# A change to a kernel

A Trainium2 kernel in raw Bass for eight cores. Each change is traced through the code before it is run; then its result is given, and at the end why.

## The inputs

From the reference program:

~~~python
D_MODEL = 1024
BATCH = 32
SEQ = 2048
DEPTH = 1
EPS = 1e-6
NEG = -1e30
D_FF = 2816
MLA_HEADS = 8
Q_LORA = 256
KV_LORA = 128
QK_NOPE = 64
QK_ROPE = 32
V_HEAD = 64
ROPE_THETA = 10000.0
Q_BLOCK = 128
SWA_HEADS = 8
SWA_KV_HEADS = 2
SWA_HEAD_DIM = 64
WINDOW = 128
REL_BUCKETS = 32
REL_MAX_DIST = 128
MLA_OUT = MLA_HEADS * V_HEAD
SWA_OUT = SWA_HEADS * SWA_HEAD_DIM
D_MIX = MLA_OUT + SWA_OUT
IN_WIDTHS = (Q_LORA, KV_LORA + QK_ROPE, SWA_HEADS * SWA_HEAD_DIM,
             SWA_KV_HEADS * SWA_HEAD_DIM, SWA_KV_HEADS * SWA_HEAD_DIM)
D_IN = sum(IN_WIDTHS)
IN_SPLITS = tuple(int(s) for s in np.cumsum(IN_WIDTHS)[:-1])
kernel_name = "hymba_mla_swa_macaron_t5"
def setup_inputs(seed: int = 0) -> dict:
    key = jax.random.key(seed)
    ks = iter(jax.random.split(key, 32))
    L = DEPTH
    def w(shape, fan_in):
        return jax.random.normal(next(ks), shape, jnp.float32) * fan_in ** -0.5
    def gain(shape):
        return 1.0 + 0.02 * jax.random.normal(next(ks), shape, jnp.float32)
    return {
        "x": jax.random.normal(next(ks), (BATCH, SEQ, D_MODEL), jnp.float32),
        "g_ffn1": gain((L, D_MODEL)),
        "w_ffn1_gate": w((L, D_MODEL, D_FF), D_MODEL),
        "w_ffn1_up": w((L, D_MODEL, D_FF), D_MODEL),
        "w_ffn1_down": w((L, D_FF, D_MODEL), D_FF),
        "g_mix": gain((L, D_MODEL)),
        "w_in": w((L, D_MODEL, D_IN), D_MODEL),
        "g_q_a": gain((L, Q_LORA)),
        "w_q_b": w((L, Q_LORA, MLA_HEADS * (QK_NOPE + QK_ROPE)), Q_LORA),
        "g_kv_a": gain((L, KV_LORA)),
        "w_kv_b": w((L, KV_LORA, MLA_HEADS * (QK_NOPE + V_HEAD)), KV_LORA),
        "attn_sinks": 0.5 * jax.random.normal(next(ks), (L, SWA_HEADS), jnp.float32),
        "rel_bias": 0.5 * jax.random.normal(next(ks), (REL_BUCKETS, SWA_HEADS), jnp.float32),
        "g_out_mla": gain((L, MLA_OUT)),
        "g_out_swa": gain((L, SWA_OUT)),
        "w_o": w((L, D_MIX, D_MODEL), D_MIX),
        "g_ffn2": gain((L, D_MODEL)),
        "w_ffn2_gate": w((L, D_MODEL, D_FF), D_MODEL),
        "w_ffn2_up": w((L, D_MODEL, D_FF), D_MODEL),
        "w_ffn2_down": w((L, D_FF, D_MODEL), D_FF),
        "g_final": gain((D_MODEL,)),
    }
~~~

## The kernel

This version passes the check below. Parts that the changes do not touch are left out, as marked.

~~~python
import contextlib
import math
import numpy as np
import concourse.bass as bass
import concourse.mybir as mybir
from concourse.bass_utils import run_bass_kernel_spmd
F32 = mybir.dt.float32
BF16 = mybir.dt.bfloat16
I32 = mybir.dt.int32
AF = mybir.ActivationFunctionType
ALU = mybir.AluOpType
D = 1024
S = 2048
DFF = 2816
NFC = DFF // 128
HFC = NFC // 2
T = 512
NTI = S // T
EPS = 1e-6
NEG = -30000.0
SC_MLA = 96.0 ** -0.5
SC_SWA = 0.125
GU = 2048
DN = HFC * 128
CW = 2048
NAB = 5
NC = 3
NPT = 8
PEG = 2
RSQ_MAGIC = 1597463007.0
EVICT, MIX, FFN, BG = -1, 0, 1, 2
# ... lines 32 to 46 left out
LAT = {"pe": 200.0, "act": 80.0, "dve": 80.0, "pool": 120.0, "sp": 0.0}
QUEUES = ("pe", "act", "dve", "pool", "sp")
DMA_RATE = 310.0
DMA_FIXED = 1700.0
PE_MARGIN = 350.0
class Plan:
    def __init__(self, nc, es):
        self.nc = nc
        self.es = es
        self.ops = []
        self.last_w = {}
        self.readers = {}
        self.last_dma = {}
    def add(self, eng, reads, writes, fn, cost, prio, sem=None, nbytes=0):
        o = Op(len(self.ops), eng, fn, cost, prio, sem, nbytes)
        deps = o.deps
        for k in reads:
            w = self.last_w.get(k)
            if w is not None:
                deps[w.num] = w
        for k in writes:
            w = self.last_w.get(k)
            if w is not None:
                deps[w.num] = w
            for r in self.readers.get(k, {}).values():
                deps[r.num] = r
        if sem is not None:
            p = self.last_dma.get(sem)
            if p is not None:
                deps[p.num] = p
            self.last_dma[sem] = o
        for k in reads:
            self.readers.setdefault(k, {})[o.num] = o
        for k in writes:
            self.last_w[k] = o
            self.readers[k] = {}
        self.ops.append(o)
        return o
    def dma(self, q, sem, reads, writes, out, in_, nbytes, prio):
        nc = self.nc
        eng = {"sp": nc.sync, "pool": nc.gpsimd, "act": nc.scalar}[q]
        return self.add(q, reads, writes, lambda: eng.dma_start(out=out, in_=in_), 60.0, prio, sem, nbytes)
    def order(self):
# ... lines 90 to 94 left out
        wait = {q: [] for q in QUEUES}
# ... lines 96 to 101 left out
        while len(out) < total:
# ... lines 103 to 115 left out
            end = free[q] + LAT[q]
            if pick.sem is not None:
                begin = max(free[q], dma_free)
                dma_free = begin + pick.nbytes / DMA_RATE
                end = dma_free + DMA_FIXED
            out.append(pick)
            for s in pick.succ:
                r = end + (PE_MARGIN if s.eng == "pe" and s.prio == MIX and q != "pe" else 0.0)
                if r > s.ready:
                    s.ready = r
# ... lines 126 to 130 left out
    def emit(self):
        nc = self.nc
        engs = {"pe": nc.tensor, "act": nc.scalar, "dve": nc.vector, "pool": nc.gpsimd, "sp": nc.sync}
        sems = {}
        count = {}
        for e in ("pe", "act", "dve", "pool"):
            sems[e] = self.es.enter_context(nc.semaphore("sem_" + e))
            count[e] = 0
        seen = {e: {} for e in engs}
        for o in self.order():
            need = {}
            for d in o.deps.values():
                name, val = d.tok
                if name == "pe" and o.eng == "pe":
                    continue
                if need.get(name, 0) < val:
                    need[name] = val
            if o.eng == "pool" and count["pool"]:
                need["pool"] = count["pool"]
            for name, val in need.items():
                if seen[o.eng].get(name, 0) < val:
                    engs[o.eng].wait_ge(sems[name], val)
                    seen[o.eng][name] = val
            inst = o.fn()
            if o.sem is None:
                name, step = o.eng, 1
            else:
                name, step = "d_" + o.sem, 16
                if name not in sems:
                    sems[name] = self.es.enter_context(nc.semaphore(name))
                    count[name] = 0
            count[name] += step
            inst.then_inc(sems[name], step)
            o.tok = (name, count[name])
        return sems, count
def mm_ns(n):
    return max(29.0, n / 2.4 + 2.5)
def dve_ns(n):
    return (n + 151) / 0.96
def act_ns(n):
    return 180.0 + n * 0.833
def build_program(NSEQ, debug=False):
    nc = bass.Bass("TRN2", target_bir_lowering=False, dynamic_dma_scratch_size=1024)
    def din(name, shape, dt=F32):
        return nc.dram_tensor(name, list(shape), dt, kind="ExternalInput").ap()
    def dscr(name, shape, dt=BF16):
        return nc.dram_tensor(name, list(shape), dt, kind="Internal").ap()
    NT = NSEQ * NTI
    xT = din("xT", [NSEQ, D, S])
    outT = nc.dram_tensor("outT", [NSEQ, D, S], F32, kind="ExternalOutput").ap()
    wgu_in = [din("wgu1", [NFC, 128, GU]), din("wgu2", [NFC, 128, GU])]
    wd_in = [din("wd1", [16, 128, DN]), din("wd2", [16, 128, DN])]
    wc_in = din("wc", [11, 128, CW])
# ... lines 184 to 187 left out
    rope_in = din("rope", [NTI, 128, 2 * T])
    wgu_s = [dscr("wgu1s", [NFC, 128, GU]), dscr("wgu2s", [NFC, 128, GU])]
    wd_s = [dscr("wd1s", [16, 128, DN]), dscr("wd2s", [16, 128, DN])]
    wc_s = dscr("wcs", [11, 128, CW])
    h_s = dscr("hs", [3, 128, 8 * T], F32)
    with contextlib.ExitStack() as es:
        es.enter_context(nc.allow_low_precision("bf16 matmul operands, fp32 accumulation"))
        pl = Plan(nc, es)
        zero_reg = nc.gpsimd.to_reg(0.0)
        def sb(name, shape, dt):
            return es.enter_context(nc.sbuf_tensor("sb_" + name, list(shape), dt))
# ... lines 199 to 204 left out
        onesK = sb("onesK", [128, 2], BF16)
        hA = sb("hA", [128, 8, T], F32)
        hB = sb("hB", [128, 8, T], F32)
        KT = sb("KT", [128, 8, S], BF16)
        VA = sb("VA", [128, 16, 8, 65], BF16)
        KZ = sb("KZ", [128, 2, 8 * 128], BF16)
        VS = sb("VS", [128, 8, 2, 65], BF16)
        uf = sb("uf", [128, 8, T], BF16)
        umb = [sb(f"um{i}", [128, NPT, T], BF16) for i in range(2)]
        act = sb("act", [128, NFC, T], BF16)
        th = sb("th", [128, 2, T], F32)
        QT = sb("QT", [128, 8, T], BF16)
        QS = sb("QS", [128, 4, T], BF16)
# ... lines 218 to 221 left out
        ckvn = sb("ckvn", [128, T], BF16)
        slotG = [sb(f"slotG{i}", [128, GU], BF16) for i in range(NAB)]
        slotC = [sb(f"slotC{i}", [128, CW], BF16) for i in range(NC)]
        sqF = sb("sqF", [128, 2, T], BF16)
        sqM = sb("sqM", [128, 2, T], BF16)
        sqX = sb("sqX", [128, 1, T], BF16)
        yF = sb("yF", [128, T], F32)
        yN = sb("yN", [128, T], F32)
        yM = sb("yM", [128, T], F32)
        t1 = om[:, 0, :]
        t2 = om[:, 1, :]
# ... lines 233 to 242 left out
        PS = [es.enter_context(nc.psum_tensor(f"ps{i}", [128, 512], F32)) for i in range(8)]
        def P(b):
            return ("P", b)
        def pe(reads, writes, fn, ns, prio):
            return pl.add("pe", reads, writes, fn, ns, prio)
        def dve(reads, writes, fn, prio, n=T):
            return pl.add("dve", reads, writes, fn, dve_ns(n), prio)
        def actop(reads, writes, fn, prio, n=T):
            return pl.add("act", reads, writes, fn, act_ns(n), prio)
        def pool(reads, writes, fn, prio, ns=640.0):
            return pl.add("pool", reads, writes, fn, ns, prio)
        pl.dma("act", "k0", [], [("gains",)], gains[:], gains_in, 22000, MIX)
        pl.dma("act", "k1", [], [("identf",)], KT[:, 7, 1024:1280].bitcast(F32), cst_in, 1 << 16, MIX)
        dve([("identf",)], [("ident",)] + [("KTn", 7, 2)],
            lambda: nc.vector.tensor_copy(out=ident[:], in_=KT[:, 7, 1024:1280].bitcast(F32)), MIX, 128)
        def late_constants(after):
            pl.dma("act", "k2", after, [("esink",)], esink[:], sinks_in.partition_broadcast(128), 4000, FFN)
            pl.dma("act", "k3", after, [("bias",)], bias[:].rearrange("p w h q -> p (w h q)"), bias_in, 1 << 20, FFN)
            actop([("esink",)], [("esink",)],
                  lambda: nc.scalar.activation(out=esink[:], in_=esink[:], func=AF.Exp), FFN, 8)
            pool([], [("VS", 0), ("VS", 1)], lambda: nc.gpsimd.memset(VS[:], 1.0), BG, 2000)
            pool([], [("KZ", 0), ("KZ", 1)], lambda: nc.gpsimd.memset(KZ[:], 0.0), BG, 2500)
            pool([], [("VA", kb) for kb in range(16)], lambda: nc.gpsimd.memset(VA[:], 1.0), BG, 9000)
        for key, tile, val in (("onesD", onesD, 1.0 / 1024), ("onesQ", onesQ, 1.0 / 256), ("onesK", onesK, 1.0 / 128)):
            dve([], [(key,)], lambda tile=tile, val=val: nc.vector.memset(tile[:], val), MIX, 128)
        STG = {}
# ... lines 269 to 271 left out
        def stage_keys(i):
            hd = range(4 * (i % 2), 4 * (i % 2) + 4)
            tis = (2 * (i // 2), 2 * (i // 2) + 1)
            return [(nm, h, ti) for nm in ("KTn", "KTpe", "KTx") for h in hd for ti in tis]
        class Ring:
            def __init__(self, name, slots):
                self.name = name
                self.slots = slots
                self.items = []
                self.made = 0
                self.used = 0
                self.casts = 0
            def want(self, src, dst, n, key, first, stages, gcol=None):
                self.items.append((src, dst, n, key, first, stages, gcol))
            def ahead(self, most=10 ** 9):
                while self.made < min(len(self.items), self.used + len(self.slots), most):
                    src, dst, n, key, first, stages, gcol = self.items[self.made]
                    s = self.made % len(self.slots)
                    slot = self.slots[s]
                    skey = (self.name, s)
                    if first:
                        stg = stages[self.casts % len(stages)]
                        buf = STG[stg]
                        self.casts += 1
                        w = n // 4
                        view = buf[:, :, 0:w]
                        pl.dma("sp", f"stg{stg}", [], stage_keys(stg),
                               view, src.rearrange("p (h t) -> p h t", h=4), n * 512, FFN)
                        o4 = slot[:, 0:n].rearrange("p (h t) -> p h t", h=4)
                        if gcol is not None:
                            for kc in range(8):
                                o1, i1 = o4[:, kc // 2, kc % 2 * 256:kc % 2 * 256 + 256], view[:, kc // 2, kc % 2 * 256:kc % 2 * 256 + 256]
                                actop(stage_keys(stg) + [("gains",)], [skey],
                                      lambda o1=o1, i1=i1, kc=kc, gcol=gcol: nc.scalar.activation(
                                          out=o1, in_=i1, func=AF.Copy, scale=gains[:, gcol + kc:gcol + kc + 1]),
                                      FFN, 256)
                        elif self.casts % 2:
                            pl.add("dve", stage_keys(stg), [skey],
                                   lambda o4=o4, view=view: nc.vector.tensor_copy(out=o4, in_=view),
                                   dve_ns(n / 2), FFN)
                        else:
                            pl.add("act", stage_keys(stg), [skey],
                                   lambda o4=o4, view=view: nc.scalar.copy(out=o4, in_=view), act_ns(n), FFN)
                        pl.dma("sp", f"st{self.name}{s}", [skey], [("scr",) + key], dst, slot[:, 0:n], n * 256, BG)
                    else:
                        pl.dma("sp", f"{self.name}{s}", [("scr",) + key], [skey], slot[:, 0:n], dst, n * 256, FFN)
                    self.made += 1
            def get(self, n):
                self.ahead()
                s = self.used % len(self.slots)
                return self.slots[s][:, 0:n], (self.name, s)
            def release(self):
                self.used += 1
                self.ahead()
        RG = Ring("G", slotG)
        RC = Ring("C", slotC)
        ST_ALL = [0, 1, 2, 3]
        ST_KT = [2, 3]
        DORDER = [(0, 0), (0, 1), (1, 0), (1, 1)] + [(hf, dc) for dc in range(2, 8) for hf in range(2)]
        def want_gu(f, g, first, st):
            RG.want(wgu_in[f][g], wgu_s[f][g], GU, ("gu", f, g), first, st)
        def want_d(f, i, first, st):
            RG.want(wd_in[f][i], wd_s[f][i], DN, ("wd", f, i), first, st)
        def want_pair():
            for hf in range(2):
                for g in range(HFC):
                    want_gu(0, hf * HFC + g, True, ST_ALL)
                for dc in range(8):
                    want_d(0, hf * 8 + dc, True, ST_ALL)
            for dc in range(8):
                want_d(0, 8 + dc, False, ST_ALL)
        def want_ffn(n, f):
            for g in range(NFC):
                want_gu(f, g, f == 1 and n == 0, ST_KT)
            for hf, dc in DORDER:
                want_d(f, hf * 8 + dc, f == 1 and n == 0, ST_KT)
        want_pair()
        for n in range(NT):
            if n >= 1:
                want_ffn(n - 1, 1)
            if n + 2 < NT:
                want_ffn(n + 2, 0)
        want_ffn(NT - 1, 1)
        CN = [2048, 1536, 2048, 2048, 2048, 2048, 1024, 2048, 2048, 2048, 2048]
        for n in range(NT):
            for i in range(11):
                RC.want(wc_in[i][:, 0:CN[i]], wc_s[i][:, 0:CN[i]], CN[i], ("c", i), n == 0, ST_KT, 35 if i >= 7 else None)
        AK = [("A", c) for c in range(8)]
        BK = [("B", c) for c in range(8)]
        UF = [("uf", c) for c in range(8)]
        def load_x(n, h=hB, hk=BK, prio=MIX):
            si, ti = divmod(n, NTI)
            src = xT[si, :, ti * T:(ti + 1) * T].rearrange("(kc p) t -> p kc t", p=128)
            for q in range(4):
                w = 2
                pl.dma("sp", f"x{hk[0][0]}{q}", [], hk[q * w:(q + 1) * w], h[:, q * w:(q + 1) * w, :],
                       src[:, q * w:(q + 1) * w, :], w << 18, prio)
        def rsqrt(bank, y, ykey, i, prio):
            b = [P(bank)]
            v, r, q = nv[:, i, 0:4], nv[:, i, 4:8], nv[:, i, 8:12]
            vk, rk, qk, hk = [("nv", i)], [("nr", i)], [("nq", i)], [("hl", i)]
            dve(b, vk, lambda: nc.vector.tensor_scalar(out=v, in0=PS[bank][:, 0:4], scalar1=EPS, scalar2=None,
                                                       op0=ALU.add), prio, 2)
            dve(vk, rk, lambda: nc.vector.tensor_scalar(
                out=r.bitcast(I32), in0=v.bitcast(I32), scalar1=-0.5, scalar2=RSQ_MAGIC, op0=ALU.mult,
                op1=ALU.add), prio, 2)
            for _ in range(2):
                dve(rk, qk, lambda: nc.vector.tensor_tensor(out=q, in0=r, in1=r, op=ALU.mult), prio, 2)
                dve(qk + vk, qk, lambda: nc.vector.scalar_tensor_tensor(
                    out=q, in0=q, scalar=-0.5, in1=v, op0=ALU.mult, op1=ALU.mult), prio, 2)
                dve(qk + rk, rk, lambda: nc.vector.scalar_tensor_tensor(
                    out=r, in0=q, scalar=1.5, in1=r, op0=ALU.add, op1=ALU.mult), prio, 2)
            hi, lo = hl[:, i, 0:4], hl[:, i, 4:8]
            dve(rk, hk, lambda: nc.vector.tensor_copy(out=hi, in_=r), prio, 2)
            dve(rk + hk, hk, lambda: nc.vector.tensor_tensor(out=lo, in0=r, in1=hi, op=ALU.subtract), prio, 2)
            def spread():
                inst = None
                for j in range(4):
                    for part in (hi, lo):
                        inst = nc.tensor.matmul(PS[bank][:, j * 128:(j + 1) * 128],
                                                lhsT=part[:, j:j + 1].to_broadcast([128, 128]), rhs=ident[:],
                                                start=(j == 0 and part is hi), stop=(part is lo),
                                                skip_group_check=True)
                return inst
            pe(hk + [("ident",)], b, spread, 8 * mm_ns(128), prio)
            actop(b, [ykey], lambda: nc.scalar.copy(out=y[:], in_=PS[bank][:]), prio)
        def token_means(bank, sq, s, ones, first, last):
            inst = None
            for j in range(4):
                inst = nc.tensor.matmul(PS[bank][:, j:j + 1], lhsT=sq[:, s, j * 128:(j + 1) * 128], rhs=ones[:, 0:1],
                                        start=(first and j == 0), stop=last, skip_group_check=True)
            return inst
        def square_stat(h, hkey, c, bank, sq, sqn, prio, last, first=None):
            s = c % sq.shape[1]
            actop([hkey], [(sqn, s)],
                  lambda: nc.scalar.activation(out=sq[:, s, :], in_=h[:, c, :], func=AF.Square), prio)
            return lambda: pe([(sqn, s), ("onesD",)], [P(bank)],
                              lambda: token_means(bank, sq, s, onesD, c == 0 if first is None else first, last), 4 * mm_ns(1), prio)
        def make_u(u, uname, h, hname, y, ykey, gcol, prio):
            for c in range(8):
                dve([(hname, c), ykey, ("gains",)], [(uname, c)],
                    lambda c=c: nc.vector.scalar_tensor_tensor(
                        out=u[:, c, :], in0=h[:, c, :], scalar=gains[:, gcol + c:gcol + c + 1], in1=y[:],
                        op0=ALU.mult, op1=ALU.mult), prio, T + 50)
        fr = [0]
        def next_f(m):
            b = fr[0] % m
            fr[0] += 1
            return b
        ACK = [("act", g) for g in range(NFC)]
        def gate_up(w2, skey, g, slot, u, UK):
# ... lines 423 to 425 left out
            def mm(a, bank, lo, hi):
                inst = None
                for kc in range(lo, hi):
                    inst = nc.tensor.matmul(PS[bank][:], lhsT=w[:, a, kc, :], rhs=u[:, kc, :],
                                            start=(kc == 0), stop=(kc == 7))
                return inst
            for a, bank in ((0, gb), (1, ub)):
                step = 1 if g == 0 and a == 0 else PEG
                for lo in range(0, 8, step):
                    pe(UK[lo:lo + step] + [skey], [P(bank)],
# ... lines 436 to 438 left out
            dve([P(gb), ("th", s)], [("th", s)],
                lambda: nc.vector.scalar_tensor_tensor(out=th[:, s, :], in0=th[:, s, :], scalar=1.0,
                                                       in1=PS[gb][:], op0=ALU.add, op1=ALU.mult), EVICT)
            dve([P(ub), ("th", s)], [("act", slot)],
                lambda: nc.vector.tensor_tensor(out=act[:, slot, :], in0=th[:, s, :], in1=PS[ub][:], op=ALU.mult),
                EVICT)
        def pair():
            tiles = ((hB, "B", uf, UF, 3, sqF, "sqF"), (hA, "A", umb[1], [(("um", 1), c) for c in range(8)], 2, sqX, "sqX"))
            fr[0] = 0
            def down(t, hf, dc, w2, skey, bank):
                h, hname = tiles[t][0:2]
                w = w2.rearrange("p (f d) -> p f d", f=HFC)
                def mm():
                    inst = None
                    for lc in range(HFC):
                        inst = nc.tensor.matmul(PS[bank][:], lhsT=w[:, lc, :], rhs=act[:, t * HFC + lc, :],
                                                start=(lc == 0), stop=(lc == HFC - 1))
                    return inst
                pe(ACK[t * HFC:(t + 1) * HFC] + [skey], [P(bank)], mm, HFC * mm_ns(T), FFN)
                dve([P(bank), (hname, dc)], [(hname, dc)],
                    lambda: nc.vector.scalar_tensor_tensor(out=h[:, dc, :], in0=PS[bank][:], scalar=0.25,
                                                           in1=h[:, dc, :], op0=ALU.mult, op1=ALU.add), EVICT)
            for hf in range(2):
                for lc in range(HFC):
                    w2, skey = RG.get(GU)
                    for t in range(2):
                        gate_up(w2, skey, hf * HFC + lc, t * HFC + lc, tiles[t][2], tiles[t][3])
                    RG.release()
                if hf == 0:
                    for dc in range(8):
                        w2, skey = RG.get(DN)
                        for t in range(2):
                            down(t, hf, dc, w2, skey, t)
                        RG.release()
            for t in range(2):
                h, hname, _, _, sbank, sq, sqn = tiles[t]
                if t == 1:
                    early_x(2)
                held = None
                for dc in range(8):
                    w2, skey = RG.get(DN)
                    down(t, 1, dc, w2, skey, dc % 2)
                    RG.release()
                    if held is not None:
                        held()
                    held = square_stat(h, (hname, dc), dc, sbank, sq, sqn, FFN, dc == 7)
                held()
                if t == 0:
                    rsqrt(3, yF, ("yF",), 1, FFN)
                    mixer_pre(0, False)
                    load_x(2)
                else:
                    rsqrt(2, yN, ("yN",), 0, FFN)
                    mixer_pre(1, False, hA, "A", AK, yN, ("yN",))
        def ffn(h, hname, between=None, stats_x=False, next_u=None):
            fr[0] = 0
            def down(hf, dc):
                w2, skey = RG.get(DN)
                w = w2.rearrange("p (f d) -> p f d", f=HFC)
                bank = dc % 2
                def mm(lo, hi):
                    inst = None
                    for g in range(lo, hi):
                        inst = nc.tensor.matmul(PS[bank][:], lhsT=w[:, g - hf * HFC, :], rhs=act[:, g, :],
                                                start=(g == 0), stop=(g == NFC - 1))
                    return inst
                base = hf * HFC
                cuts = (0, 4, 8, HFC) if (hf, dc) != (1, 0) else (0, 4, 7, 9, 10, HFC)
                for lo, hi in zip(cuts, cuts[1:]):
                    pe(ACK[base + lo:base + hi] + [skey], [P(bank)], lambda lo=lo, hi=hi: mm(base + lo, base + hi),
                       (hi - lo) * mm_ns(T), FFN)
                RG.release()
                if hf == 1:
                    dve([P(bank), (hname, dc)], [(hname, dc)],
                        lambda: nc.vector.scalar_tensor_tensor(out=h[:, dc, :], in0=PS[bank][:], scalar=0.25,
                                                               in1=h[:, dc, :], op0=ALU.mult, op1=ALU.add), EVICT)
            for g in range(NFC):
                w2, skey = RG.get(GU)
                gate_up(w2, skey, g, g, uf, UF)
                RG.release()
            if between is not None:
                between()
            held = []
            for hf, dc in DORDER:
                down(hf, dc)
                for fn in held:
                    fn()
                held = []
                if hf == 1:
                    held.append(square_stat(h, (hname, dc), dc, 3, sqF, "sqF", FFN, dc == 7))
                    if stats_x and dc in (1, 2, 3):
                        for c in ((0, 1, 2), (3, 4, 5), (6, 7))[dc - 1]:
                            x_stat(c)()
                        if dc == 3:
                            rsqrt(2, yN, ("yN",), 0, FFN)
                            next_u()
            for fn in held:
                fn()
            rsqrt(3, yF, ("yF",), 1, FFN)
        def x_stat(c):
            return square_stat(hB, ("B", c), c, 2, sqX, "sqX", FFN, c == 7)
        def early_x(n):
            si, ti = divmod(n, NTI)
            src = xT[si, :, ti * T:(ti + 1) * T].rearrange("(kc p) t -> p kc t", p=128)
            for q in range(2):
                pl.dma("sp", f"x{q}", [], stage_keys(2 + q), STG[2 + q], src[:, 4 * q:4 * q + 4, :], 1 << 20, MIX)
            for c in range(8):
                square_stat(STG[2 + c // 4], ("KTn", c, 2), c % 4, 2, sqX, "sqX", FFN, c == 7, c == 0)()
            rsqrt(2, yN, ("yN",), 0, FFN)
            for c in range(8):
                dve([("KTn", c, 2), ("yN",), ("gains",)], [("uf", c)],
                    lambda c=c: nc.vector.scalar_tensor_tensor(
                        out=uf[:, c, :], in0=STG[2 + c // 4][:, c % 4, :], scalar=gains[:, c:c + 1], in1=yN[:],
                        op0=ALU.mult, op1=ALU.mult), FFN, T + 50)
        def mixer_pre(n, keep, h=hB, hname="B", hk=BK, y=yF, ykey=("yF",)):
            make_u(umb[n % 2], ("um", n % 2), h, hname, y, ykey, 8, MIX)
            if keep:
                return
            for q in range(2):
                pl.dma("sp", f"sp{q}", hk[4 * q:4 * q + 4], [("hs", n % 3, q)],
                       h_s[n % 3][:, q * 4 * T:(q + 1) * 4 * T],
                       h[:, 4 * q:4 * q + 4, :].rearrange("p c t -> p (c t)"), 1 << 20, MIX)
        mr = [4]
        def next_m(m=4):
            b = 4 + mr[0] % m
            mr[0] += 1
            return b
        OMK = [("om", hd) for hd in range(8)]
        T1 = [("t1",)] + OMK
        T2 = [("t2",)] + OMK
        QK = [("QTn", h) for h in range(8)] + [("QTp", h) for h in range(8)]
        def mixer(n, kept):
            si, ti = divmod(n, NTI)
            c0 = ti * T
            par = ti % 2
            um = umb[n % 2]
            un = ("um", n % 2)
            UM = [(un, c) for c in range(NPT)]
            hM, hMn = (hB, "B") if kept else (hA, "A")
            pl.dma("sp", "rope", [], [("rope",)] + OMK, rope.rearrange("p a t -> p (a t)"), rope_in[ti], 1 << 19, FFN)
            if not kept:
                for q in range(4):
                    pl.dma("sp", f"rl{q}", [("hs", n % 3, q // 2)], AK[2 * q:2 * q + 2],
                           hA[:, 2 * q:2 * q + 2, :].rearrange("p c t -> p (c t)"),
                           h_s[n % 3][:, q * 2 * T:(q + 1) * 2 * T], 1 << 19, MIX)
            def proj(w, lo, bank):
                inst = None
                for kc in range(8):
                    inst = nc.tensor.matmul(PS[bank][:], lhsT=w[:, kc, lo:lo + 128], rhs=um[:, kc, :],
                                            start=(kc == 0), stop=(kc == 7))
                return inst
            def norm_stat(banks, ones, okey):
                for i, b in enumerate(banks):
                    actop([P(b)], [("sqM", i)],
                          lambda i=i, b=b: nc.scalar.activation(out=sqM[:, i, :], in_=PS[b][:], func=AF.Square), MIX)
                bs = next_m()
                def mm():
                    inst = None
                    for i in range(len(banks)):
                        inst = token_means(bs, sqM, i, ones, i == 0, i == len(banks) - 1)
                    return inst
                pe([("sqM", i) for i in range(len(banks))] + [okey], [P(bs)], mm, len(banks) * 4 * mm_ns(1), MIX)
                rsqrt(bs, yM, ("yM",), 2, MIX)
            w2, skey = RC.get(2048)
            w = w2.rearrange("p (k f) -> p k f", k=8)
            bq = [next_m(), next_m()]
            for c in range(2):
                pe(UM + [skey], [P(bq[c])], lambda c=c, w=w: proj(w, c * 128, bq[c]), 8 * mm_ns(T), MIX)
            RC.release()
            norm_stat(bq, onesQ, ("onesQ",))
            for c in range(2):
                dve([P(bq[c]), ("yM",), ("gains",)], [("cqn",), ("onb", 0), ("onb", 1)],
                    lambda c=c: nc.vector.scalar_tensor_tensor(
                        out=cqn[:, c, :], in0=PS[bq[c]][:], scalar=gains[:, 32 + c:33 + c], in1=yM[:],
                        op0=ALU.mult, op1=ALU.mult), MIX, T + 50)
            w2, skey = RC.get(1536)
            w = w2.rearrange("p (k f) -> p k f", k=8)
            bkv = next_m()
            pe(UM + [skey], [P(bkv)], lambda w=w: proj(w, 0, bkv), 8 * mm_ns(T), MIX)
            bkp = next_m()
            pe(UM + [skey], [P(bkp)], lambda w=w: proj(w, 64, bkp), 8 * mm_ns(T), MIX)
            RC.release()
            dve([P(bkp), ("rope",)], T1,
                lambda: nc.vector.tensor_tensor(out=t1[64:96, :], in0=PS[bkp][64:96, :], in1=rope[64:96, 0, :],
                                                op=ALU.mult), MIX)
            dve([P(bkp), ("rope",)], T2,
                lambda: nc.vector.tensor_tensor(out=t2[64:96, :], in0=PS[bkp][96:128, :], in1=rope[96:128, 1, :],
                                                op=ALU.mult), MIX)
            kper = KT[96:128, 0, c0:c0 + T]
            dve([("t1",), ("t2",)], [("KTx", 0, ti)],
                lambda: nc.vector.tensor_tensor(out=kper, in0=t1[64:96, :], in1=t2[64:96, :], op=ALU.add), MIX)
            for hd in range(8):
                pool([("KTx", 0, ti)], [("KTpe", hd, ti)],
                     lambda hd=hd: nc.gpsimd.tensor_copy(out=KT[64:96, hd, c0:c0 + T], in_=kper), MIX)
            norm_stat([bkv], onesK, ("onesK",))
            dve([P(bkv), ("yM",), ("gains",)], [("ckvn",)],
                lambda: nc.vector.scalar_tensor_tensor(out=ckvn[:], in0=PS[bkv][:], scalar=gains[:, 34:35], in1=yM[:],
                                                       op0=ALU.mult, op1=ALU.mult), MIX, T + 50)
            w2, skey = RC.get(2048)
# ... lines 638 to 645 left out
            def vmm(w=w, bv=bv):
                inst = None
                for j in range(4):
                    for kc in range(8):
                        inst = nc.tensor.matmul(PS[bv][:, j * 128:(j + 1) * 128], lhsT=um[:, kc, j * 128:(j + 1) * 128],
                                                rhs=w[:, kc, 128:256], start=(kc == 0), stop=(kc == 7))
                return inst
# ... lines 653 to 669 left out
            CQ = [("cqn",), skey]
            def qmm(bank, lo):
                inst = None
                for kc in range(2):
                    inst = nc.tensor.matmul(PS[bank][:], lhsT=wq[:, kc, lo:lo + 128], rhs=cqn[:, kc, :],
                                            start=(kc == 0), stop=(kc == 1))
                return inst
            for qd in range(2):
# ... lines 678 to 687 left out
                dve([("t1",), ("t2",)], [("sqM", qd)],
                    lambda qd=qd: nc.vector.tensor_tensor(out=sqM[:, qd, :], in0=t1[:], in1=t2[:], op=ALU.add), MIX)
                for a4 in range(4):
                    hd = 4 * qd + a4
                    pool([("sqM", qd)], [("QTp", hd)],
                         lambda a4=a4, hd=hd, qd=qd: nc.gpsimd.tensor_copy(
                             out=QT[64:96, hd, :], in_=sqM[32 * a4:32 * a4 + 32, qd, :]), MIX)
            for pr in range(4):
# ... lines 696 to 712 left out
            for j in range(4):
# ... lines 714 to 718 left out
                if j % 2 == 0:
                    actop([P(bv)], [("VA", kb)],
                          lambda bv=bv, kb=kb: nc.scalar.copy(out=VA[:, kb, :, 0:64],
                                                              in_=PS[bv][:].rearrange("p (h d) -> p h d", h=8)), MIX)
                else:
                    dve([P(bv)], [("VA", kb)],
                        lambda bv=bv, kb=kb: nc.vector.tensor_copy(out=VA[:, kb, :, 0:64],
# ... lines 726 to 728 left out
            OB = 7
# ... lines 730 to 732 left out
            LA = 3
# ... lines 734 to 736 left out
            def next_pt():
                ps = pt[0] % NPT
                pt[0] += 1
                assert ps not in held_pt
                held_pt.add(ps)
                return ps
            def scores(i):
# ... lines 744 to 746 left out
                N = T - q0
# ... lines 748 to 757 left out
                if diag:
                    pool([(un, ps)], [(un, ps)],
                         lambda: nc.gpsimd.affine_select(out=um[:, ps, 0:128], in_=um[:, ps, 0:128],
                                                         pattern=[[1, 128]], compare_op=ALU.is_ge, fill=zero_reg,
                                                         base=0, channel_multiplier=-1), MIX, 450.0)
# ... lines 763 to 767 left out
                def mm():
                    inst = None
                    for j in range(j0, 4):
                        inst = nc.tensor.matmul(PS[OB][:, j * 65:(j + 1) * 65],
                                                lhsT=um[:, ps, (j - j0) * 128:(j - j0 + 1) * 128],
                                                rhs=VA[:, kb, hd, :], start=(kb == 0 and j == 0),
                                                stop=(kb == 4 * ti + j), skip_group_check=True)
                    return inst
# ... lines 776 to 788 left out
            def whichs_of(j):
                return ([0] if 4 * ti + j > 0 else []) + [1]
            def swa_score(j, g, wh):
                kbk = (4 * ti + j - 1 + wh) % 8
# ... lines 793 to 797 left out
                dve([P(sbk), ("bias",)], [P(sbk)],
                    lambda: nc.vector.scalar_tensor_tensor(
                        out=PS[sbk][:], in0=PS[sbk][:], scalar=SC_SWA,
                        in1=bias[:, wh, 4 * g:4 * g + 4, :].rearrange("p h q -> p (h q)"),
                        op0=ALU.mult, op1=ALU.add), MIX)
                ps = next_pt()
                actop([P(sbk)], [(un, ps)],
                      lambda: nc.scalar.activation(out=um[:, ps, :], in_=PS[sbk][:], func=AF.Exp), MIX)
                pts[(j, g, wh)] = (ps, kbk)
            def swa_pv(j, g):
# ... lines 808 to 811 left out
                def pv():
                    inst = None
                    first = True
                    for hh in range(4):
                        for wi, wh in enumerate(whichs):
                            ps, kbk = pts[(j, g, wh)]
                            inst = nc.tensor.matmul(PS[ob][:, hh * 65:(hh + 1) * 65],
                                                    lhsT=um[:, ps, hh * 128:(hh + 1) * 128],
                                                    rhs=VS[:, kbk, g, :], start=first,
                                                    stop=(wi == len(whichs) - 1), skip_group_check=True)
                            first = False
                    return inst
                pe([(un, pts[(j, g, wh)][0]) for wh in whichs] +
                   [("VS", pts[(j, g, wh)][1] // 4) for wh in whichs], [P(ob)], pv,
                   4 * len(whichs) * mm_ns(65), MIX)
                dve([P(ob), ("esink",)], [("den", g)],
                    lambda: nc.vector.tensor_tensor(
                        out=den[:, g, :], in0=PS[ob][:, 0:260].rearrange("p (j c) -> p j c", c=65)[:, :, 64],
                        in1=esink[:, 4 * g:4 * g + 4], op=ALU.add), MIX, 10)
                dve([("den", g)], [("rdens", g)],
                    lambda: nc.vector.reciprocal(out=rdens[:, g, :], in_=den[:, g, :]), MIX, 30)
# ... lines 833 to 837 left out
            def finish(src, skeys, j, w, dst, dkeys):
# ... lines 839 to 844 left out
                vk, rk, qk = [("ssq", i)], [("rs", i)], [("rt", i)]
                dve(vk, vk, lambda: nc.vector.tensor_scalar(out=v, in0=v, scalar1=EPS, scalar2=None, op0=ALU.add),
                    MIX, 2)
                dve(vk, rk, lambda: nc.vector.tensor_scalar(
                    out=r.bitcast(I32), in0=v.bitcast(I32), scalar1=-0.5, scalar2=RSQ_MAGIC, op0=ALU.mult,
                    op1=ALU.add), MIX, 2)
                for _ in range(2):
                    dve(rk + vk, qk, lambda: nc.vector.scalar_tensor_tensor(
                        out=q, in0=r, scalar=r, in1=v, op0=ALU.mult, op1=ALU.mult), MIX, 2)
                    dve(qk, qk, lambda: nc.vector.tensor_scalar(
                        out=q, in0=q, scalar1=-0.5, scalar2=1.5, op0=ALU.mult, op1=ALU.add), MIX, 2)
                    dve(qk + rk, rk, lambda: nc.vector.tensor_tensor(out=r, in0=q, in1=r, op=ALU.mult), MIX, 2)
                dve(skeys + [("rs", i)], [("onb", s2), ("cqn",)], lambda: nc.vector.tensor_scalar(
# ... lines 858 to 860 left out
                def trn():
                    inst = None
                    for c in range(4):
                        inst = nc.tensor.transpose(tp[:, c * 128:(c + 1) * 128], onb[:, s2, c * 128:(c + 1) * 128],
                                                   ident[:])
                    return inst
                pe([("onb", s2), ("ident",)], [P(bt)], trn, 4 * 60.0, MIX)
                src4 = tp.rearrange("p (c t) -> p c t", c=4)
                if w:
                    actop([P(bt)], dkeys, lambda: nc.scalar.copy(out=dst, in_=src4), MIX)
                else:
                    dve([P(bt)], dkeys, lambda: nc.vector.tensor_copy(out=dst, in_=src4), MIX)
            def swa_out(j, g):
                swa_pv(j, g)
                if g:
                    finish(osw[:, j % 2, :], [("osw", j % 2)], j, 1, oS[:, :, j * 128:(j + 1) * 128], [("oS", j)])
# ... lines 877 to 893 left out
            for _, jg in due:
                swa_out(*jg)
            for j in range(4):
                finish(om[:, j, :], OMK, j, 0, QT[:, 0:4, j * 128:(j + 1) * 128], [("uo", j)] + QK)
            held = None
            for q in range(4):
                w2, skey = RC.get(2048)
                wo = w2.rearrange("p (k d) -> p k d", k=8)
                for dd in range(2):
                    dc = 2 * q + dd
                    bank = next_m(3)
                    def mm(bank=bank, dd=dd, wo=wo):
                        inst = None
                        for kc in range(8):
                            inst = nc.tensor.matmul(PS[bank][:], lhsT=wo[:, kc, dd * 128:(dd + 1) * 128],
                                                    rhs=(QT[:, kc, :] if kc < 4 else oS[:, kc - 4, :]),
                                                    start=(kc == 0), stop=(kc == 7))
                        return inst
                    pe(QK + [(nm, j) for nm in ("uo", "oS") for j in range(4)] + [skey], [P(bank)], mm, 8 * mm_ns(T), MIX)
                    if held is not None:
                        held()
                    dve([P(bank), (hMn, dc)], [(hMn, dc)],
                        lambda bank=bank, dc=dc: nc.vector.tensor_tensor(out=hM[:, dc, :], in0=PS[bank][:],
                                                                         in1=hM[:, dc, :], op=ALU.add), MIX)
                    held = square_stat(hM, (hMn, dc), dc, OB, sqM, "sqM", MIX, dc == 7)
                RC.release()
            held()
            rsqrt(OB, yM, ("yM",), 2, MIX)
            mr[0] = 0
        def finish_tile(n, h, hname):
            si, ti = divmod(n, NTI)
            hk = [(hname, c) for c in range(8)]
            dst = outT[si, :, ti * T:(ti + 1) * T].rearrange("(kc p) t -> p kc t", p=128)
            for c in range(8):
                dve([hk[c], ("yF",), ("gains",)], [hk[c]],
                    lambda c=c: nc.vector.scalar_tensor_tensor(
                        out=h[:, c, :], in0=h[:, c, :], scalar=gains[:, 24 + c:25 + c], in1=yF[:],
                        op0=ALU.mult, op1=ALU.mult), FFN, T + 50)
                if c % 2:
                    pl.dma("sp", f"o{c // 2}", hk[c - 1:c + 1], [], dst[:, c - 1:c + 1, :], h[:, c - 1:c + 1, :],
                           1 << 19, MIX)
        def next_u():
            make_u(uf, "uf", hB, "B", yN, ("yN",), 0, FFN)
        def first_half(n, between=None):
            ffn(hB, "B", between)
            mixer_pre(n, n + 1 == NT)
            if n + 1 < NT:
                load_x(n + 1)
        load_x(0)
        RG.ahead(2)
        load_x(1, hA, AK, FFN)
        RG.ahead()
        for c in range(8):
            x_stat(c)()
        rsqrt(2, yN, ("yN",), 0, FFN)
        next_u()
        late_constants([("uf", 7)])
        for c in range(8):
            square_stat(hA, ("A", c), c, 3, sqF, "sqF", FFN, c == 7)()
        rsqrt(3, yM, ("yM",), 2, FFN)
        make_u(umb[1], ("um", 1), hA, "A", yM, ("yM",), 0, FFN)
        pair()
        for n in range(NT):
            lead = n + 2 < NT
            kept = n + 1 == NT
            if n >= 1:
                ffn(hA, "A", None, lead, next_u)
                finish_tile(n - 1, hA, "A")
            mixer(n, kept)
            def mixed_u():
                if kept:
                    make_u(uf, "uf", hB, "B", yM, ("yM",), 16, FFN)
                else:
                    make_u(uf, "uf", hA, "A", yM, ("yM",), 16, FFN)
            if lead:
                first_half(n + 2, mixed_u)
            else:
                mixed_u()
        ffn(hB, "B")
        finish_tile(NT - 1, hB, "B")
        sems, count = pl.emit()
        for q in range(4):
            nc.sync.wait_ge(sems[f"d_o{q}"], count[f"d_o{q}"])
            nc.gpsimd.wait_ge(sems[f"d_o{q}"], count[f"d_o{q}"])
    if debug:
        nc.plan = pl
    return nc
def _t5_bucket(dist):
    n = np.maximum(dist, 0)
    max_exact = 16
    nf = np.maximum(n, 1).astype(np.float32)
    large = max_exact + (np.log(nf / max_exact) / math.log(128 / max_exact) * (32 - max_exact)).astype(np.int32)
    large = np.minimum(large, 31)
    return np.where(n < max_exact, n, large)
def _constants():
    cst = np.eye(128, dtype=np.float32)
    pos = np.arange(S, dtype=np.float32)
    inv_freq = (10000.0 ** (-np.arange(0, 32, 2, dtype=np.float32) / 32)).astype(np.float32)
    ang = pos[None, :] * inv_freq[:, None]
    cos = np.cos(ang).astype(np.float32)
    sin = np.sin(ang).astype(np.float32)
    cos_t = np.concatenate([cos, cos], axis=0)
    sin_t = np.concatenate([-sin, sin], axis=0)
    rope = np.zeros((NTI, 4, 32, 2, T), np.float32)
    for ti in range(NTI):
        rope[ti, :, :, 0, :] = cos_t[None, :, ti * T:(ti + 1) * T]
        rope[ti, :, :, 1, :] = sin_t[None, :, ti * T:(ti + 1) * T]
    return cst, rope.reshape(NTI, 128, 2 * T)
def _bias_layout(rel):
    k = np.arange(128)[:, None]
    q = np.arange(128)[None, :]
    out = np.full((128, 2, 8, 128), NEG, np.float32)
    for w, dist in enumerate((q - k + 128, q - k)):
        ok = (dist >= 0) & (dist < 128)
        bucket = _t5_bucket(dist)
        for hd in range(8):
            out[:, w, hd, :] = np.where(ok, rel[bucket, hd], np.float32(NEG))
    return out.reshape(128, 2 * 8 * 128)
def _kc_layout(w):
    K, F = w.shape
    return np.ascontiguousarray(w.reshape(K // 128, 128, F).transpose(1, 0, 2))
def prepare_shared(inp):
    f32 = np.float32
    sh = {}
    for f, (gn, un, dn) in enumerate([("w_ffn1_gate", "w_ffn1_up", "w_ffn1_down"),
# ... lines 1019 to 1021 left out
        wgu = np.stack([wg.reshape(128, 8, NFC, 128), wu.reshape(128, 8, NFC, 128)], axis=0)
        sh[f"wgu{f + 1}"] = np.ascontiguousarray(wgu.transpose(3, 1, 0, 2, 4)).reshape(NFC, 128, GU)
        wd = np.asarray(inp[dn][0], f32).reshape(2, HFC, 128, 8, 128)
        sh[f"wd{f + 1}"] = np.ascontiguousarray(wd.transpose(0, 3, 2, 1, 4)).reshape(16, 128, DN)
# ... lines 1026 to 1048 left out
    def gl(g):
        return np.asarray(g, f32).reshape(-1, 128).T
# ... lines 1051 to 1058 left out
_PROG_CACHE = {}
def kernel(**inputs):
    x = np.asarray(inputs["x"], np.float32)
    B = x.shape[0]
    ncores = 8
    nseq = B // ncores
    if nseq not in _PROG_CACHE:
        _PROG_CACHE[nseq] = build_program(nseq)
    nc = _PROG_CACHE[nseq]
# ... lines 1068 to 1079 left out
~~~

## The check

Each version is built for the chip and then run in the instruction-level simulator with its race detector on. The run must end, and the outputs must be finite and agree with the reference within bounds. A version can fail by a data race, a semaphore race, a deadlock, NaN or inf, wrong values, a read of memory that it has not written, or a refusal by the build. The simulator fills memory that was never written with NaN and refuses most reads of bytes that still belong to an earlier tile.

## Change 1, to the kernel above

~~~diff
--- before.py
+++ after.py
@@ -939,6 +939,8 @@
             mixer_pre(n, n + 1 == NT)
             if n + 1 < NT:
                 load_x(n + 1)
+        for g in range(4):
+            pl.add("pool", [], [("scrx", g)], lambda g=g: nc.gpsimd.dma_start(out=wgu_s[1][g], in_=wgu_in[1][g]), 60.0, BG, f"cv{g}", GU * 512)
         load_x(0)
         RG.ahead(2)
         load_x(1, hA, AK, FFN)
~~~

### Trace

1. The single hunk adds, before `load_x(0)`, four plan operations on the Pool queue. For g = 0..3 each issues a DMA from `wgu_in[1][g]` to `wgu_s[1][g]`. The plan keys are reads `[]` and writes `("scrx", g)`, the DMA semaphores are `d_cv0`..`d_cv3`, and the size figure is `GU * 512`. No SBUF tile, PSUM bank or ring slot is touched.

2. Do the arguments fit? `add(self, eng, reads, writes, fn, cost, prio, sem=None, nbytes=0)` receives "pool", the lists, the lambda, 60.0, BG, `cv{g}` and 1048576. The lambda binds `g=g`, so each trip has its own index. That size is 128 * 2048 * 4 = 1048576, the fp32 source bytes. Both ends are [128, 2048]: `din("wgu2", [NFC, 128, GU])` and `dscr("wgu2s", [NFC, 128, GU])`. With NFC = 22, indices 0..3 are in bounds.

3. Is fp32 to bf16 in a DMA legal here? The Trainium skill's page on DMA ties a cast during DMA to SWDGE, issued from GpSimd, and `nc.gpsimd.dma_start` is that queue. The build uses `dynamic_dma_scratch_size=1024`, and the other printed DMAs go to "sp" or "act", so these are new users of that scratch. The skill does not say how a builder checks such a size; a refusal remains possible but unshown.

4. Semaphore accounting: in `emit`, `o.sem` is set, so the name is `d_cv0` with step 16 and count 16, and likewise for the other three. Each semaphore has one increment. The line `if o.eng == "pool" and count["pool"]` uses the engine's own count, which these DMAs do not raise. No later wait uses a count that they change. No cycle arises either, since the four operations have no dependencies and no dependents.

5. Who else writes `wgu_s[1][0..3]`? `want_ffn` calls `want_gu(f, g, f == 1 and n == 0, ST_KT)`, so the tile n = 0 with f = 1 is a first use. With NSEQ = 4, NT = 16. `want_pair` queues 2*(11+8)+8 = 46 items; n = 0 adds 38 for `want_ffn(2, 0)`; item 84 is then `want_gu(1, 0, True, ST_KT)`. It uses slot 84 % 5 = 4. There were 38 casts earlier, so stage ST_KT[0] = 2 is loaded and the count becomes 39, giving the VectorE cast.

6. That item ends in `pl.dma("sp", f"st{self.name}{s}", [skey], [("scr",) + key], dst, ...)`: an SP store into `wgu_s[1][0]`, under the key `("scr", "gu", 1, 0)`. Items 85..87 store g = 1, 2, 3 through slots 0, 1, 2. Does the plan link them to the Pool DMAs? The keys are `("scrx", g)` and `("scr", "gu", 1, g)`. They differ, so `last_w` gives no edge.

7. Could another chain supply the order? An operation waits on `d_cv{g}` only if a dependency's token has that name. Dependencies come from a shared key or from `last_dma[sem]`; nobody else uses either. The closing waits are on `d_o{q}` only. Later Pool instructions wait on `sems["pool"]`, which says nothing of a DMA's landing. Thus no wait anywhere observes the Pool writes' completion.

8. Could early issue stand in? The operations are BG and ready at once, so they probably finish long before item 84. That is elapsed time, not order: the Trainium skill's DMA page says nothing orders DMAs across the 16 engines and that the completion semaphore is the ordering available. The SP store and the Pool DMA are two unordered writes to the same DRAM bytes.

9. Readers: for n = 1 and later, f = 1, `first` is False, so `pl.dma("sp", f"{self.name}{s}", [("scr",) + key], [skey], ...)` loads `wgu_s[1][g]` at item 46 + 38*3 = 160 for g = 0, slot 0. It waits on the SP store and not on `d_cv0`, so a write against a read is unordered too.

10. Would values differ? `want_gu` passes no `gcol`, so the ring's cast is a plain conversion of the same source. Either write should leave essentially the same weights, so wrong numbers or NaN are unlikely. Tile n = 0 takes its operand from the slot, not from the scratch.

11. Ranking: the unordered DRAM writes of `wgu_s[1][0..3]`, by Pool DMA and by SP store, exist on every schedule, as `d_cv{g}` is never awaited. A refusal over descriptor scratch is only possible. The forecast is a data race in DRAM, with correct values otherwise likely.

Verdict before the run: it fails with a data race (chance of passing: 14 in 100).

### Result

The version failed with a data race.

~~~text
RaceCondition: Single-core race (core 0)
WRITE(wgu2s) without proper synchronization with prior op WRITE(wgu2s) that updates d_cv1 to 16, but this WRITE only waited on d_cv1 >= 0. Both are SDMA packets (numbered per (queue, engine) ring, over the whole run, in the order their producers registered them): prior is packets on SWDGE queue 0 (qPoolDynamic) engines 0,1,2,3,4,5,6,7,8,9,10,11,12,13,14,15 (#1 on engine 0); current is packets on HWDGE queue of SP (qSPDynamicHW) engines 0,1,2,3,4,5,6,7,8,9,10,11,12,13,14,15 (#170 on engine 0): different DMA queues, and nothing but a waited semaphore orders packets across queues. Remedy: wait th [cut]
Prior Instruction I-48 :  PL DMACopy out=[dt.bfloat16@wgu2s_set+262144:[[16384, 16], [1, 16384]]] in=[dt.float32@wgu2_set+262144:[[16384, 16], [1, 16384]]] queue=qPoolDynamic mode=Copy oob_is_err=True cce_op=AluOpType.bypass single_packet=False ant_dge_precooked=False  update:S[d_cv1]+=16
Current Instruction I-4882 :  SP DMACopy out=[dt.bfloat16@wgu2s_set+262144:[[2048, 128], [1, 2048]]] in=[dt.bfloat16@sb_slotG0_set:[[2048, 128], [1, 2048]]] queue=qSPDynamicHW mode=Copy oob_is_err=True cce_op=AluOpType.bypass single_packet=False ant_dge_precooked=True  update:S[d_stG0]+=16
~~~

## Trying a fix

Steps 6 and 7 found it: key `("scrx", g)` never meets `("scr", "gu", 1, g)`. The cut message reports g = 1 (offset 262144 = 128 * 2048): `d_cv1` against the `d_stG0` store from `slotG0`. The Pool write needs the ring's key, for all four g.

~~~diff
--- before.py
+++ after.py
@@ -941,5 +941,5 @@
                 load_x(n + 1)
         for g in range(4):
-            pl.add("pool", [], [("scrx", g)], lambda g=g: nc.gpsimd.dma_start(out=wgu_s[1][g], in_=wgu_in[1][g]), 60.0, BG, f"cv{g}", GU * 512)
+            pl.add("pool", [], [("scr", "gu", 1, g)], lambda g=g: nc.gpsimd.dma_start(out=wgu_s[1][g], in_=wgu_in[1][g]), 60.0, BG, f"cv{g}", GU * 512)
         load_x(0)
         RG.ahead(2)
~~~

`last_w` now gives each first SP store the Pool DMA as a dependency, so SP waits for `d_cv{g}` >= 16 before it overwrites that chunk. Later loads wait for the store and issue on SP after that wait. Each `d_cv{g}` has one increment and the Pool DMAs have no dependencies, so no cycle arises. No space total changes. The new edges may shift the planned order; a second fault hidden behind the first is the remaining, small risk. Chance of passing: 93 in 100.

The patched version passed the check.

The run confirms that the shared key orders each Pool write before the SP store; the patched version was not run on a chip. It cures the fault with one needed wait per chunk. The Pool copies are still overwritten before any load, so the conversion serves no reader. Making `want_gu(f, g, f == 1 and n == 0, ST_KT)` load those four chunks would use it; that is untested.

## Why change 1 failed

The Trainium skill's DMA page gives the deciding rule: nothing orders DMAs across the 16 engines by itself, and the ordering it gives a kernel author is the completion semaphore. Before the change, the SP store was the only writer of these chunks, and its `("scr", ...)` key ordered it with the later loads.

On a chip the order is likewise not guaranteed. Both writes carry the same source converted to bf16, so damage may not show; whether the two conversions agree bit for bit is not run.

The trace in hindsight. Steps 5 to 7 decided it. Recounting gives 46 + 38 = 84 for g = 0 and item 85 in slot 0 for g = 1, which the message bears out, and 46 + 38 * 3 = 160 for the later load of g = 0.

The result settles the doubt in step 3: the casting Pool DMA was built and reached the race detector. The read race of step 9 was not reported; in the patched version that load waits for a store that itself waited for the Pool write. Step 10's view that the values would match is not tested, since the SP store overwrites the Pool copy before any load. Why g = 1 was reported rather than g = 0 is not shown, as `order` is partly left out.

To carry over. When a change adds an operation, match the actual bytes it writes against every existing reader and writer, and the bytes it reads against every writer, because `add` draws dependencies only from equal keys or a shared DMA semaphore, and a new key name meets nothing. Issuing it early gives no order across queues.
